# A change to a kernel

A Trainium2 kernel in raw Bass. Each change is traced through the code before it is run; then its result is given, and at the end why.

## The inputs

From the reference program:

~~~python
D_MODEL = 1024
BATCH = 1
SEQ = 512
DEPTH = 1
HEAD_DIM = 64
PLE_DIM = 256
RMS_EPS = 1e-6
DIL_HEADS = 8
DIL_PATTERNS = ((128, 1), (512, 4), (2048, 16))
DIL_BLOCK = 128
NSA_HEADS = 8
NSA_KV_HEADS = 2
CMP_BLOCK = 32
CMP_STRIDE = 16
CMP_HIDDEN = 256
SLC_BLOCK = 64
SLC_TOP_N = 16
SLC_FORCE = 1e9
WIN_SIZE = 512
WIN_BLOCK = 128
NSA_Q_CHUNK = 64
N_EXPERTS = 64
TOP_K = 8
N_GROUPS = 8
TOP_GROUPS = 4
EXPERT_HIDDEN = 256
SHARED_HIDDEN = 256
ROUTED_SCALE = 2.5
MOE_BLOCK = 256
A_WIDTH = DIL_HEADS * HEAD_DIM
B_WIDTH = NSA_HEADS * HEAD_DIM
KV_WIDTH = NSA_KV_HEADS * HEAD_DIM
IN_SIZES = (A_WIDTH, A_WIDTH, A_WIDTH, B_WIDTH, KV_WIDTH, KV_WIDTH, KV_WIDTH, KV_WIDTH, KV_WIDTH, KV_WIDTH, 3 * NSA_HEADS, D_MODEL, D_MODEL)
IN_COLS = sum(IN_SIZES)
kernel_name = "hybrid_dilated_nsa_moe_block"
~~~

The reference program's inputs, by name, type and shape:

~~~text
x: float32 [1, 512, 1024]
p: float32 [1, 1, 512, 256]
g_mix: float32 [1, 1024]
w_in: float32 [1, 1024, 4888]
cmp_pos_k: float32 [1, 32, 64]
cmp_w1_k: float32 [1, 2048, 256]
cmp_b1_k: float32 [1, 256]
cmp_w2_k: float32 [1, 256, 64]
cmp_pos_v: float32 [1, 32, 64]
cmp_w1_v: float32 [1, 2048, 256]
cmp_b1_v: float32 [1, 256]
cmp_w2_v: float32 [1, 256, 64]
w_branch_a: float32 [1, 512, 1024]
w_branch_b: float32 [1, 512, 1024]
w_out: float32 [1, 1024, 1024]
g_ffn: float32 [1, 1024]
w_router: float32 [1, 1024, 64]
router_bias: float32 [1, 64]
w_gate: float32 [1, 64, 1024, 256]
w_up: float32 [1, 64, 1024, 256]
w_down: float32 [1, 64, 256, 1024]
ws_gate: float32 [1, 1024, 256]
ws_up: float32 [1, 1024, 256]
ws_down: float32 [1, 256, 1024]
g_ple: float32 [1, 1024]
w_ple_gate: float32 [1, 1024, 1024]
w_ple: float32 [1, 256, 1024]
g_final: float32 [1024]
~~~

## The kernel

This version passes the check below. Parts that the changes do not touch are left out, as marked.

~~~python
from contextlib import ExitStack
import numpy as np
import concourse.bass as bass
from concourse import mybir
F32 = mybir.dt.float32
F32R = mybir.dt.float32r
I32 = mybir.dt.int32
BF16 = mybir.dt.bfloat16
ALU = mybir.AluOpType
ACT = mybir.ActivationFunctionType
AX_X = mybir.AxisListType.X
P = 128
S = 512
D = 1024
NT = S // P
KD = D // P
# ... lines 17 to 26 left out
COL_GB = COL_GA + D
# ... lines 28 to 40 left out
WORK = 6600
WORDS = 53200
PASSES = ((0, 0), (0, 1), (1, 0))
def constants():
# ... lines 45 to 59 left out
    parts = [
        ("ident", np.eye(P)),
# ... lines 62 to 79 left out
        ("nhalf", row([-0.5] * NT)),
    ]
    place, at = {}, 0
    for name, a in parts:
        place[name] = (at, a.shape[1])
        at += a.shape[1]
    return np.ascontiguousarray(np.concatenate([a for _, a in parts], axis=1).astype(np.float32)), place
def build(nc, a, dbg=None):
    dbg = dbg or {}
    place = constants()[1]
    ncst = sum(n for _, n in place.values())
    xn2_d = nc.dram_tensor("xn2_rows", (S, D), F32, kind="Internal").ap()
    rows_d = nc.dram_tensor("expert_rows", (S * 8, D), F32, kind="Internal").ap()
    ctx = ExitStack()
    with ctx:
# ... lines 95 to 100 left out
        def sem(name):
            return ctx.enter_context(nc.semaphore(name))
        H0 = (ncst + 7) // 8 * 8
        Y0 = H0 + NT * D
        G0 = Y0 + NT * D
# ... lines 106 to 111 left out
        cst = sb("cst", 0, [P, ncst])
        C = {k: cst[:, o:o + n] for k, (o, n) in place.items()}
        ident = C["ident"]
        h = sb("h", H0, [P, NT, D])
        y = sb("y", Y0, [P, NT, D])
        gateT = sb("gateT", G0, [P, 2 * KD, S])
        r1 = sb("r1", R0, [P, 6144])
        work = sb("work", K0, [P, WORK])
        small = sb("small", S0, [P, 640])
        x_hl = sb("x_hl", X0, [P, 2, KD, S], F32R)
# ... lines 122 to 124 left out
        s_gpk = sem("s_gpk")
        bank = [ps(f"bank{i}", [P, 512]) for i in range(8)]
# ... lines 127 to 136 left out
        s_rawp = [sem(f"s_rawp{i}") for i in range(5)]
        s_split = sem("s_split")
        s_w_hi = sem("s_w_hi")
# ... lines 140 to 191 left out
        def rest_of_piece(buf, slot):
            nc.gpsimd.tensor_tensor(w6_hl[:, slot, 1], raw_at[buf], w6_hl[:, slot, 0].bitcast(F32), ALU.subtract).then_inc(s_split, 1)
# ... lines 194 to 200 left out
                             a["w_branch_b"][0].rearrange("(g k p) n -> g p k n", g=2, p=DH)[g, :, :, cols]).then_inc(s_rawp[buf_of[n]], 16)
        def load_out_piece(sp, j):
            c = WO[j][0]
            load_piece(sp, WO_PIECE + j, chunks(a["w_out"][0])[:, :, c * P:(c + 1) * P])
        s_cst, s_ident, s_x, s_g = sem("s_cst"), sem("s_ident"), [sem(f"s_x{t}") for t in range(NT)], sem("s_g")
        w2 = r1[:, 5120:5504].rearrange("p (c n) -> p c n", c=2)
        b1c = small[:, 104:108]
        pos_rows = r1[0:32, 5504:5632]
        pos2, pos2x = small[:, 108:140], small[:, 448:480]
# ... lines 210 to 221 stand in the diff
        hTc = small[:, 188:436].rearrange("p (i c n) -> p i c n", i=2, c=2)
        rowsum = small[:, 140:148].rearrange("p (b i) -> p b i", b=4)
        minus_max = small[:, 148:156].rearrange("p (b i) -> p b i", b=4)
        coef = small[:, 156:164].rearrange("p (b i) -> p b i", b=4)
        c_max, c_sum, c_coef = (small[:, 188 + 8 * i:196 + 8 * i].rearrange("p (i t) -> p i t", i=2) for i in range(3))
        qT = work[:, 0:1024].rearrange("p (b n) -> p b n", b=2)
        kT = work[:, 1024:2560].rearrange("p (b n) -> p b n", b=3)
        pT = work[:, 3584:5632].rearrange("p (b i n) -> p b i n", b=2, i=2)
        bias_c = work[:, 5632:5880].rearrange("p (i t n) -> p i t n", i=2, t=NT)
        sc = h[:, 0:3, :].rearrange("p a b -> p (a b)").rearrange("p (b i n) -> p b i n", b=3, i=2)
        vv = [work[:, 2560:3584].rearrange("p (t n) -> p t n", t=NT), h[:, 3, :].rearrange("p (t n) -> p t n", t=NT)]
# ... lines 233 to 235 left out
        F = {n: sem("f_" + n) for n in "done evicted scored biased exped scaled transposed copied values y_out".split()}
        s_hid, s_gelu, s_cmp = sem("s_hid"), sem("s_gelu"), sem("s_cmp")
        s_w1, s_posT = sem("s_w1"), sem("s_posT")
        s_xagain = sem("s_xagain")
        s_hg = sem("s_head_gates")
        s_yhi, s_ylo, s_c = sem("s_y_hi"), sem("s_y_lo"), sem("s_c")
# ... lines 242 to 288 left out
        def values_of(u, j, i):
            if u["br"] is None:
                c = (u["pair"] % 2) * P + DH * i
                return vv[u["pair"] // 2][:, j, c:c + DH]
            c = (u["br"] - 1) * P + DH * i
            return vv[0][:, j, c:c + DH]
        def blocks_of(i, half):
            return y[:, 2 * i + half, 512:512 + 16 * NC].rearrange("p (t g n) -> p t g n", t=8, g=2)
        def n_of(u):
            return P * (u["qt"] + 1)
# ... lines 299 to 308 stand in the diff
                sp.dma_start(b1c[:, 2 * i:2 * i + 2], a["cmp_b1_" + n][0].rearrange("(c p) -> p c", p=P),
                             allow_slow_non_contiguous=True).then_inc(s_w2, 16)
                sp.dma_start(pos_rows[16 * i:16 * i + 16, :],
                             a["cmp_pos_" + n][0].rearrange("(t two) d -> t (two d)", two=2)).then_inc(s_pos, 16)
# ... lines 313 to 318 stand in the diff
            sp.dma_start(w1[0], a["cmp_w1_k"][0].rearrange("(t p) n -> p t n", p=P)).then_inc(s_w1, 16)
            sp.dma_start(w2[:, :, 0:DH], a["cmp_w2_k"][0].rearrange("(c p) n -> p c n", p=P)).then_inc(s_w2, 16)
            sp.dma_start(w2[:, :, DH:2 * DH], a["cmp_w2_k"][0].rearrange("(c p) n -> p c n", p=P)).then_inc(s_w2, 16)
            sp.dma_start(w2[:, :, 2 * DH:3 * DH], a["cmp_w2_v"][0].rearrange("(c p) n -> p c n", p=P)).then_inc(s_w2, 16)
            sp.dma_start(gpk[:, :], a["g_ple"][0].rearrange("(k p) -> p k", p=P), allow_slow_non_contiguous=True).then_inc(s_gpk, 16)
            load_columns(sp, 7)
            sp.dma_start(w1[1], a["cmp_w1_v"][0].rearrange("(t p) n -> p t n", p=P)).then_inc(s_w1, 16)
            for n in range(8, WM_PIECE):
                load_columns(sp, n)
            for m in range(KD):
                load_merge_piece(sp, m)
            sp.wait_ge(F["values"], NU)
            sp.dma_start(h[:, :, :], a["x"][0].rearrange("(t p) n -> p t n", p=P)).then_inc(s_xagain, 16)
# ... lines 332 to 339 stand in the diff
            for n in range(N_ACT_HI):
                pool.wait_ge(s_w_hi, n + 1)
                rest_of_piece(buf_of[n], slot_at[n])
            for n in range(N_ACT_HI, WM_PIECE):
                pool.wait_ge(s_rawp[buf_of[n]], landed[n])
                if freed_by[n] >= 0:
                    pool.wait_ge(F["done"], read_by[freed_by[n]])
                split_piece(pool, buf_of[n], slot_at[n])
            for m in range(5):
                n = WM_PIECE + m
                pool.wait_ge(s_rawp[buf_of[n]], landed[n])
                if SLOT_WM[m] < 5:
                    pool.wait_ge(F["done"], read_by[last_in[SLOT_WM[m]]])
                else:
# ... lines 354 to 362 stand in the diff
                        last.then_inc(s_tp, 1)
            def part(f, j):
                v = products[f]
                out = bank[BF[f % 2]]
                if j == 0 and f >= 2:
                    pe.wait_ge(F["evicted"], f - 1)
                if v[0] == "wide":
                    n = v[1]
                    if j == 0:
                        pe.wait_ge(s_split, n + 1)
                    for k in range(2 * j, 2 * j + 2):
                        if f == 0:
                            pe.wait_ge(s_lo, k + 1)
                        for i, (zx, zw) in enumerate(PASSES):
                            last = nc.tensor.matmul(out[:, :], w6_hl[:, slot_at[n], zw, k, :], x_hl[:, zx, k, :],
                                                    start=k + i == 0, stop=k == KD - 1 and i == 2)
                elif v[0] == "rows":
# ... lines 380 to 383 left out
                    for k in range(4 * (j % 2), 4 * (j % 2) + 4):
                        for i, (zx, zw) in enumerate(PASSES):
                            last = nc.tensor.matmul(out[:, (t % 2) * 256:(t % 2) * 256 + 256], x_hl[:, zx, k, t * P:(t + 1) * P],
                                                    w6_hl[:, slot_at[n]:slot_at[n] + 2, zw, k, :], start=k + i == 0, stop=k == KD - 1 and i == 2)
                else:
                    if j == 0:
                        pe.wait_ge(s_hg, 2)
                    for k in range(2 * j, 2 * j + 2):
                        for i, (zx, zw) in enumerate(PASSES):
                            last = nc.tensor.matmul(out[0:24, :], gn_hl[:, zw, k, :], x_hl[:, zx, k, :], start=k + i == 0, stop=k == KD - 1 and i == 2)
# ... lines 394 to 410 left out
            def turn(i):
                u = units[i]
                for hh in range(2):
# ... lines 414 to 416 left out
                    for j in range(NT if u["br"] == 0 else u["qt"] + 1):
                        if u["br"] == 0:
                            last = nc.tensor.transpose(bank[BT[hh]][0:NC, j * P:(j + 1) * P], sc[:, i % 3, hh, j * NC:(j + 1) * NC], ident)
                        else:
                            last = nc.tensor.transpose(bank[BT[hh]][:, j * P:(j + 1) * P], sc[:, i % 3, hh, j * P:(j + 1) * P], ident)
# ... lines 422 to 441 left out
            for f in range(N_FIRST):
                for j in range(4):
                    part(f, j)
                if f == 0:
                    pe.wait_ge(s_pos, 32)
                    pe.wait_ge(s_lo, KD)
                    nc.tensor.transpose(bank[BT[1]][:, 0:32], pos_rows, ident[0:32, 0:32]).then_inc(s_posT, 1)
            pe.wait_ge(F["evicted"], products.index(("gates",)) + 1)
            for t in range(NT):
                last = nc.tensor.transpose(bank[BT[0]][:, t * 24:(t + 1) * 24], gnT[:, t * P:(t + 1) * P], ident[0:24, 0:24])
# ... lines 452 to 478 left out
                    pe.wait_ge(s_cmp, 2)
                    pe.wait_ge(s_hg, 4)
                turn(i)
                for v in now[(len(now) + 1) // 2:]:
                    part(*v)
                if i:
                    values(i - 1)
            values(NU - 1)
        def front_vector(dve):
# ... lines 488 to 505 stand in the diff
                    for par in range(2):
                        for g in range(2):
                            src = slice(64 * g, 64 * g + 64)
                            pos = (pos2 if g == par else pos2x)[src, 16 * i + 8 * half:16 * i + 8 * half + 8]
                            last = nc.vector.tensor_tensor(blocks_of(i, half)[64 * par:64 * par + 64, :, g], raw_kv[src, par, :, half:half + NC],
                                                           pos.unsqueeze(2).to_broadcast([64, 8, NC]), ALU.add)
                return last
            def evict(f):
                v = products[f]
# ... lines 515 to 523 left out
                else:
# ... lines 525 to 527 left out
                    elif name[0] == "q":
# ... lines 529 to 531 left out
                        last = nc.vector.tensor_scalar(qT[:, p_ % 2], src[:, :], -(DH ** -0.5), None, ALU.mult)
# ... lines 533 to 540 left out
            def slope_of(p_, hh):
                if p_ < 4:
                    return C["slopes_a"][:, 2 * p_ + hh:2 * p_ + hh + 1]
                return C["slopes_b"][:, 4 * hh + p_ - 4:4 * hh + p_ - 3]
            def make_bias(p_):
                if p_ == 0:
                    dve.wait_ge(s_cst, 16)
                for hh in range(2):
                    nc.vector.scalar_tensor_tensor(out=bias[:, p_ % 2, hh, :], in0=C["dist"], scalar=slope_of(p_, hh),
                                                   in1=C["mdil" if p_ < 4 else "mfull"], op0=ALU.mult, op1=ALU.add)
            def make_compressed_bias(p_):
                for hh in range(2):
                    nc.vector.scalar_tensor_tensor(out=bias_c[:, hh].rearrange("p t n -> p (t n)"), in0=C["dcmp"],
                                                   scalar=slope_of(p_, hh), in1=C["mcmp"], op0=ALU.mult, op1=ALU.add)
            def add_bias(i):
# ... lines 556 to 559 left out
                if u["br"] == 0:
# ... lines 561 to 569 left out
                    nc.vector.tensor_tensor(s4, s4, c_max.unsqueeze(3).to_broadcast([P, 2, NT, NC]), ALU.subtract).then_inc(s_c, 1)
                    return
                for hh in range(2):
                    nc.vector.tensor_tensor_reduce(out=sc[:, i % 3, hh, 0:n_of(u)], in0=bank[BS[hh]][:, 0:n_of(u)],
                                                   in1=bias[:, u["pair"] % 2, hh, S - n_of(u):S], scale=1.0, scalar=0.1 * BIG, op0=ALU.add, op1=ALU.min,
                                                   accum_out=minus_max[:, i % 4, hh:hh + 1]).then_inc(F["biased"], 1)
            def scale(i):
# ... lines 577 to 579 left out
                if u["br"] == 0:
# ... lines 581 to 587 left out
                    nc.vector.tensor_tensor(c_coef, c_coef, g3[:, :, 0, :, u["pair"] - 4].rearrange("p t g -> p g t"), ALU.mult)
                    dve.drain()
                    for hh in range(2):
                        nc.vector.tensor_tensor(s4[:, hh], s4[:, hh], c_coef[:, hh].unsqueeze(2).to_broadcast([P, NT, NC]),
                                                ALU.mult).then_inc(F["scaled"], 1)
# ... lines 593 to 596 left out
                if u["br"]:
                    nc.vector.tensor_tensor(c, c, g3[:, u["qt"], u["br"], :, u["pair"] - 4], ALU.mult)
                    dve.drain()
                for hh in range(2):
                    nc.vector.tensor_scalar(sc[:, i % 3, hh, 0:n_of(u)], sc[:, i % 3, hh, 0:n_of(u)], c[:, hh:hh + 1], None, ALU.mult).then_inc(F["scaled"], 1)
# ... lines 602 to 606 left out
            for f in range(N_FIRST):
                if f == 2:
                    dve.wait_ge(s_hg, 1)
                    nc.vector.tensor_tensor(gn_hl[:, 1], gn_w, gn_hl[:, 0].bitcast(F32), ALU.subtract).then_inc(s_hg, 1)
# ... lines 611 to 620 left out
            scale(0)
            for i in range(NU):
                if i + 2 < NU:
                    add_bias(i + 2)
                if i + 1 < NU:
                    scale(i + 1)
# ... lines 627 to 632 left out
                    dve.drain()
                if i + 2 == last_unit[3] or (i + 2 < NU and units[i + 2]["br"] == 0 and units[i + 2]["pair"] < 7):
                    make_compressed_bias(units[i + 2]["pair"] + 1)
                    dve.drain()
            for k in range(KD):
                dve.wait_ge(s_yhi, k + 1)
                nc.vector.tensor_tensor(x_hl[:, 1, k, :], yT[:, k, :], x_hl[:, 0, k, :].bitcast(F32), ALU.subtract).then_inc(s_ylo, 1)
        def front_scalar(act):
            def round_first(n):
                act.wait_ge(s_rawp[buf_of[n]], landed[n])
# ... lines 643 to 653 stand in the diff
                round_first(n)
            act.wait_ge(s_hg, 3)
            nc.scalar.activation(gates, psv(BT[0], NT, 24), ACT.Sigmoid).then_inc(s_hg, 1)
            for i in range(2):
                act.wait_ge(s_hid, i + 1)
                act.wait_ge(s_w2, 80)
                for c in range(2):
                    nc.scalar.activation(hTc[:, i, c, :], bank[BV[i]][:, c * 64:c * 64 + 2 * NC], ACT.Gelu_apprx_tanh,
                                         bias=b1c[:, 2 * i + c:2 * i + c + 1]).then_inc(s_gelu, 1)
            def exps(i):
                u = units[i]
                if u["br"] == 0:
                    act.wait_ge(s_c, u["pair"] - 3)
                    for hh in range(2):
                        nc.scalar.activation(sc[:, i % 3, hh, 0:NT * NC], sc[:, i % 3, hh, 0:NT * NC], ACT.Exp, scale=-1.0).then_inc(F["exped"], 1)
                    return
                for hh in range(2):
                    act.wait_ge(F["biased"], 2 * i + hh + 1)
                    nc.scalar.activation(sc[:, i % 3, hh, 0:n_of(u)], sc[:, i % 3, hh, 0:n_of(u)], ACT.Exp, scale=-1.0,
                                         bias=minus_max[:, i % 4, hh:hh + 1], accum_out=rowsum[:, i % 4, hh:hh + 1]).then_inc(F["exped"], 1)
            def copies(i):
# ... lines 675 to 677 left out
                for hh in range(2):
                    act.wait_ge(F["transposed"], 2 * i + hh + 1)
                    rows, n = (slice(0, NC), S) if u["br"] == 0 else (slice(0, P), n_of(u))
                    nc.scalar.copy(pT[rows, i % 2, hh, 0:n], bank[BT[hh]][rows, 0:n]).then_inc(F["copied"], 1)
            exps(0)
            exps(1)
            for i in range(NU):
# ... lines 685 to 687 left out
                if i >= 2 and units[i - 2]["pair"] != units[i - 1]["pair"]:
                    p_ = units[i - 2]["pair"]
                    act.wait_ge(F["values"], last_unit[p_] + 1)
                    nc.scalar.copy(yT[:, p_, :], bank[BV[p_ % 2]][:, :]).then_inc(F["y_out"], 1)
            act.wait_ge(F["done"], NF)
            for k in range(KD - 1):
                nc.scalar.copy(x_hl[:, 0, k, :], yT[:, k, :]).then_inc(s_yhi, 1)
            act.wait_ge(F["values"], NU)
            nc.scalar.copy(yT[:, 7, :], bank[BV[1]][:, :]).then_inc(F["y_out"], 1)
            nc.scalar.copy(x_hl[:, 0, 7, :], bank[BV[1]][:, :]).then_inc(s_yhi, 1)
# ... lines 698 to 703 left out
        xpart = small[:, 96:104]
        at = [0]
        def wk(n, *dims):
            v = work[:, at[0]:at[0] + n]
# ... lines 708 to 740 left out
        slot_of, landed_at, before, holder = {}, {}, {}, {}
# ... lines 742 to 775 left out
        tile = C["slot"][:, 0:NOV]
# ... lines 777 to 780 left out
        shT = [sb(f"shared_hT{t}", o, [P, 2, P]) for t, o in enumerate((G0 + 7168, place["mfull"][0], place["mfull"][0] + 256, N0))]
        wsd = [sb("w_shared_down0", K0 + (at_moe + 7) // 8 * 8, [P, D]), sb("w_shared_down1", place["dist"][0], [P, D])]
        assert at_moe + 8 + D <= WORK - 3072
# ... lines 784 to 787 left out
        jcmp = sb("overflow_ends", place["dist"][0], [P, 16, NE])[:, :, :]
        beyond, novT = small[:, 128:384], small[:, 384:512]
        ovs, nov, oven, rank2, rank3 = (small[:, o:o + n] for o, n in ((512, NE), (576, NE), (128, NE), (192, NOV), (224, NOV)))
# ... lines 791 to 793 left out
        Wd = [sb(f"down{b}", o, [P, 2, D])[:, :, :] for b, o in enumerate(down_at)]
        osb_t = sb("rows_out", G0 + 6144, [P, 2, D])
        osb = [osb_t[:, b, :] for b in range(2)]
        xgT = sb("xgT", K0 + WORK - 1024, [P, KD, CAP])[:, :, :]
        xg_t = sb("xg", X0 + 18432, [P, 2, D])
        xg = [xg_t[:, b, :] for b in range(2)]
        cn = ("sig merged_pe merged mt_hi mt_lo wo_done h_done ms rr xn stored xt_done xt_dve xt_act r_done listing_pe listing_act listing_dve "
              "gu_done silu hid hT_pe hT dn_done dn_out tables").split()
        M = {n: sem("m_" + n) for n in cn}
        LISTING = {}
        for engine, done in (("pe", "counts maskT_pe wnT_pe sorted sorted_too pos_pe offs_pe"), ("act", "sco maskT wnT"),
                             ("dve", "mask wn cnt_sb perm smask order over_pe over")):
            for n, name in enumerate(done.split()):
                LISTING[name] = (M["listing_" + engine], n + 1)
        s_ws, s_wr, s_g2, s_wsd = sem("s_ws"), sem("s_wr"), sem("s_g2"), sem("s_wsd")
        s_raw = [sem(f"s_raw{b}") for b in range(NSLOT)]
        s_wd = [sem(f"s_wd{b}") for b in range(NSLOT)]
        xg_f = [sem(f"s_xg{b}") for b in range(2)]
        stored = [sem(f"s_stored{b}") for b in range(2)]
        dn = "oh list idx xt_pe x_in gu silu hid hT_pe hT dn o_dve o_act".split()
        E = {n: sem("e_" + n) for n in dn}
        s_xz = sem("s_xz")
# ... lines 816 to 822 left out
        def one_hot(dve, s):
# ... lines 824 to 831 left out
            for r, row, n, at_ in pieces:
                last = nc.vector.tensor_tensor(onehot[:, :, row:row + n], C["slot"][:, at_:at_ + n].unsqueeze(1).to_broadcast([P, NT, n]),
                                               posm[:, r, :].unsqueeze(2).to_broadcast([P, NT, n]), ALU.is_equal)
            last.then_inc(E["oh"], 1)
        def take_lists(dve, g, src):
# ... lines 837 to 844 left out
            nc.vector.scalar_tensor_tensor(out=dst[:, to], in0=place4[:, 0:n], scalar=8.0, in1=listed[:, 0:n, 2], op0=ALU.mult, op1=ALU.add)
# ... lines 846 to 858 left out
        def middle_sync(sp):
# ... lines 860 to 863 left out
            sp.dma_start(rb, a["router_bias"][0].partition_broadcast(P)).then_inc(s_wr, 16)
            sp.dma_start(gbc2, a["g_ffn"][0].partition_broadcast(P)).then_inc(s_g2, 16)
# ... lines 866 to 882 left out
        def middle_gpsimd(pool):
# ... lines 884 to 886 left out
            for t in range(NT):
                pool.wait_ge(M["ms"], t + 1)
                nc.gpsimd.tensor_tensor(xpart[:, 4 + t:5 + t], xpart[:, t:t + 1], C["nhalf"][:, 0:1], ALU.pow).then_inc(M["rr"], 1)
# ... lines 890 to 908 left out
        def middle_tensor(pe):
            for m in range(KD):
# ... lines 911 to 913 left out
                for i in range(2):
                    for k in range(4 * i, 4 * i + 4):
                        if m == 0:
                            pe.wait_ge(s_ylo, k + 1)
                        for j, (zx, zw) in enumerate(PASSES):
                            last = nc.tensor.matmul(bank[2 * (m % 4) + i][:, :], w6_hl[:, SLOT_OF[m], zw, k, :], x_hl[:, zx, k, :],
                                                    start=k % 4 + j == 0, stop=k % 4 == 3 and j == 2)
                last.then_inc(M["merged_pe"], 1)
            def out_proj(t, q):
                lo = (2, 4, 0, 2)[q]
                n = 0
                for k in range(KD):
                    if t == q == 0:
                        pe.wait_ge(M["mt_lo"], k + 1)
                    for zx, zw in PASSES:
                        last = nc.tensor.matmul(bank[t][:, (q % 2) * 256:(q % 2 + 1) * 256], x_hl[:, zx, k, t * P:(t + 1) * P],
# ... lines 930 to 932 left out
            def transpose_xn(t):
# ... lines 934 to 937 left out
                for k in range(KD):
                    last = nc.tensor.transpose(bank[4 + k // 4][:, (k % 4) * P:(k % 4 + 1) * P],
                                               y[:, t, k * P:(k + 1) * P], ident)
# ... lines 941 to 977 left out
            for t in range(NT):
                nc.tensor.matmul(bank[7][0:NE, 0:P], mask[:, t, :], C["ones"], start=t == 0, stop=t == NT - 1)
            for t in range(NT):
                last = nc.tensor.matmul(bank[7][:, 128:128 + NE], C["ones"], mask[:, t, :], start=t == 0, stop=t == NT - 1)
            last.then_inc(M["listing_pe"], 1)
            for t in range(NT):
                last = nc.tensor.transpose(bank[6][0:NE, t * P:(t + 1) * P], mask[:, t, :], ident)
            last.then_inc(M["listing_pe"], 1)
            pe.wait_ge(*LISTING["wn"])
            for t in range(NT):
                last = nc.tensor.transpose(bank[4][0:NE, t * P:(t + 1) * P], wn[:, t, :], ident)
# ... lines 989 to 993 left out
            nc.tensor.matmul(bank[7][0:1, 448:512], C["e_col"][0:NE, :], perm[0:NE, :], start=True, stop=True).then_inc(M["listing_pe"], 1)
# ... lines 995 to 1000 left out
            for t in range(NT):
                for v in range(t + 1):
                    last = nc.tensor.matmul(bank[6][:, t * NE:(t + 1) * NE], C["tri"] if v == t else C["ones"],
# ... lines 1004 to 1013 left out
            for t in range(NT):
                pe.wait_ge(M["hid"], t + 1)
                for c in range(2):
                    last = nc.tensor.transpose(bank[7 * (t // 2)][:, (t % 2) * 256 + c * P:(t % 2) * 256 + (c + 1) * P], shid[:, t, c * P:(c + 1) * P], ident)
# ... lines 1018 to 1023 left out
            nc.tensor.matmul(bank[4][:, 384:448], novT[0:NE, :], C["tri64"][0:NE, :], start=True, stop=True)
            nc.tensor.matmul(bank[4][:, 448:512], novT[0:NE, :], ident[0:NE, 0:NE], start=True, stop=True).then_inc(M["listing_pe"], 1)
        def middle_scalar(act):
            def round_piece(n):
                act.wait_ge(s_rawp[buf_of[n]], landed[n])
                nc.scalar.copy(w6_hl[:, SLOT_OF[n - WM_PIECE], 0], raw_at[buf_of[n]]).then_inc(s_w_hi, 1)
# ... lines 1030 to 1042 left out
            for k in range(KD):
                nc.scalar.copy(x_hl[:, 0, k, :], mT[:, k, :]).then_inc(M["mt_hi"], 1)
# ... lines 1045 to 1047 left out
            for t in range(NT):
                act.wait_ge(M["xt_done"], t + 1)
                nc.scalar.copy(xn2T[:, 4:8, t * P:(t + 1) * P], psv(5, 4, P)).then_inc(M["xt_act"], 1)
# ... lines 1051 to 1053 left out
            nc.scalar.copy(maskT[0:NE], bank[6][0:NE, :].rearrange("p (t n) -> p t n", t=NT)).then_inc(M["listing_act"], 1)
            act.wait_ge(*LISTING["wnT_pe"])
            nc.scalar.copy(wnT[0:NE], bank[4][0:NE, :].rearrange("p (t n) -> p t n", t=NT)).then_inc(M["listing_act"], 1)
# ... lines 1057 to 1059 left out
            for t in range(NT):
                act.wait_ge(M["hT_pe"], 2 * (t // 2) + 2)
                nc.scalar.copy(shT[t][:, :, :], bank[7 * (t // 2)][:, (t % 2) * 256:(t % 2) * 256 + 256].rearrange("p (c n) -> p c n", c=2)).then_inc(M["hT"], 1)
        def middle_vector(dve):
            for m in range(KD):
                dve.wait_ge(M["sig"], m + 1)
                dve.wait_ge(M["merged_pe"], m + 1)
                nc.vector.tensor_tensor(gateT[:, m, :], gateT[:, m, :], bank[2 * (m % 4)][:, :], ALU.mult)
                nc.vector.tensor_tensor(gateT[:, KD + m, :], gateT[:, KD + m, :], bank[2 * (m % 4) + 1][:, :], ALU.mult)
                dve.drain()
                nc.vector.tensor_tensor(mT[:, m, :], gateT[:, m, :], gateT[:, KD + m, :], ALU.add).then_inc(M["merged"], 1)
            for k in range(KD):
                dve.wait_ge(M["mt_hi"], k + 1)
                nc.vector.tensor_tensor(x_hl[:, 1, k, :], mT[:, k, :], x_hl[:, 0, k, :].bitcast(F32), ALU.subtract).then_inc(M["mt_lo"], 1)
# ... lines 1074 to 1078 left out
            for t in range(NT):
# ... lines 1080 to 1083 left out
                dve.wait_ge(M["rr"], t + 1)
                nc.vector.scalar_tensor_tensor(out=y[:, t, :], in0=h[:, t, :], scalar=xpart[:, 4 + t:5 + t], in1=gbc2,
                                               op0=ALU.mult, op1=ALU.mult).then_inc(M["xn"], 1)
                dve.wait_ge(M["xt_done"], t + 1)
                nc.vector.tensor_copy(xn2T[:, 0:4, t * P:(t + 1) * P], psv(4, 4, P)).then_inc(M["xt_dve"], 1)
            nc.vector.tensor_copy(tokw[:, :, :, 0], C["tok_a"].unsqueeze(1).to_broadcast([P, NE, NT]))
            nc.vector.tensor_copy(tokw[:, :, :, 1], C["tok_b"].unsqueeze(1).to_broadcast([P, NE, NT]))
# ... lines 1091 to 1102 left out
            before = C["before8"].rearrange("p (a b) -> p a b", a=NG).unsqueeze(1).to_broadcast([P, NT, NG, NG])
# ... lines 1104 to 1106 left out
            nc.vector.tensor_tensor(pair2, pair2, before, ALU.mult)
# ... lines 1108 to 1114 left out
            nc.vector.tensor_scalar(gneg, gm, 1.0, BIG, ALU.subtract, ALU.mult)
            each = lambda v: v.rearrange("p t g -> p (t g)").unsqueeze(2).to_broadcast([P, NT * NG, 8])
            flat8 = lambda v: v.rearrange("p t (g e) -> p (t g) e", g=NG)
            nc.vector.tensor_tensor(flat8(selm), flat8(sel), each(gm), ALU.mult)
# ... lines 1119 to 1129 left out
            nc.vector.tensor_tensor(wn, sco, mask, ALU.mult)
# ... lines 1131 to 1135 left out
            nc.vector.tensor_scalar(wsum, wsum, ROUTED_SCALE, None, ALU.mult)
            dve.drain()
            nc.vector.tensor_tensor(wn, wn, wsum.unsqueeze(2).to_broadcast([P, NT, NE]), ALU.mult).then_inc(M["listing_dve"], 1)
            dve.wait_ge(*LISTING["counts"])
            nc.vector.scalar_tensor_tensor(out=keys[0:NE], in0=bank[7][0:NE, 128:128 + NE], scalar=float(NE), in1=C["key_row"][0:NE],
                                           op0=ALU.mult, op1=ALU.add)
            nc.vector.scalar_tensor_tensor(out=own_key[0:NE], in0=bank[7][0:NE, 0:1], scalar=float(NE), in1=C["key_col"][0:NE],
                                           op0=ALU.mult, op1=ALU.add)
            nc.vector.tensor_copy(cnt_sb[0:NE, :], bank[7][0:NE, 0:P]).then_inc(M["listing_dve"], 1)
            dve.drain()
            nc.vector.scalar_tensor_tensor(out=above[0:NE], in0=keys[0:NE], scalar=own_key[0:NE], in1=C["ones"][0:NE, 0:NE],
                                           op0=ALU.is_gt, op1=ALU.mult)
# ... lines 1148 to 1150 left out
            nc.vector.tensor_scalar(perm[0:NE], C["slot"][0:NE, 0:NE], my_rank[0:NE], None, ALU.is_equal).then_inc(M["listing_dve"], 1)
# ... lines 1152 to 1156 left out
            for c in range(3):
# ... lines 1158 to 1160 left out
                if c < 2:
                    nc.vector.tensor_tensor(wn, left, part_c, ALU.subtract)
# ... lines 1163 to 1170 left out
            nc.vector.tensor_scalar(tokw[:, :, :, 2].rearrange("p e t -> p t e"), src, 1.0, None, ALU.subtract)
# ... lines 1172 to 1174 left out
            nc.vector.tensor_tensor(rep, pos1, smask, ALU.mult)
            dve.drain()
            nc.vector.tensor_scalar(posm.rearrange("p e t -> p t e"), rep, 1.0, None, ALU.subtract)
            dve.drain()
            for s in range(4):
                one_hot(dve, s)
                if s == 0:
                    nc.vector.tensor_scalar(beyond[0:NE, 0:P], bank[5][0:NE, 256:256 + P], C["cap_col"][0:NE], None, ALU.subtract).then_inc(M["listing_dve"], 1)
            take_lists(dve, 0, bank[4][:, 256:256 + 4 * LIST])
            for t in range(NT):
                dve.wait_ge(M["silu"], t + 1)
                nc.vector.tensor_tensor(shid[:, t, :], shid[:, t, :], bank[t][:, EH:2 * EH], ALU.mult).then_inc(M["hid"], 1)
# ... lines 1187 to 1205 left out
        def tables_before(dve, g):
# ... lines 1207 to 1214 left out
            nc.vector.tensor_tensor(cmp_, cmp_, nov.unsqueeze(1).to_broadcast([P, n, NE]), ALU.mult)
# ... lines 1216 to 1218 left out
        def tables_of_rows(dve):
            nc.vector.tensor_scalar(etab, rank2, float(NE - 1), None, ALU.min)
            nc.vector.tensor_tensor(rank3, tile, rank3, ALU.subtract)
            nc.vector.tensor_scalar(q128, rank2, float(NFULL + 2 * NTRIO), 32.0, ALU.is_lt, ALU.mult)
            nc.vector.tensor_scalar(rank2, rank2, float(NFULL), 32.0, ALU.is_lt, ALU.mult)
# ... lines 1224 to 1226 left out
            nc.vector.scalar_tensor_tensor(out=q128, in0=rank3, scalar=float(CAP), in1=q128, op0=ALU.mult, op1=ALU.add)
# ... lines 1228 to 1233 left out
        emb = sb("emb", gu6[5], [P, NT, D])
        x3 = [sb(f"x3_{b}", o, [P, 2, KD, P], F32R) for b, o in enumerate((down6[5], gu6[0]))]
        sigt = [sb("sig_ple0", gu6[0] + 2048, [P, D]), sb("sig_ple1", place["mdil"][0], [P, D])]
        early = sb("ple_early", gu6[0], [P, 4, D])
        prow = early[:, 0, :].rearrange("p (t n) -> p t n", t=NT)
        wpl = [early[:, 1, :], early[:, 2, :]]
        gfin = early[:, 3, :]
        junk = sb("squares", place["dist"][0], [P, D])[:, :]
        pTt = junk.rearrange("p (c n) -> p c n", c=2)
        wg_at = [gu6[2] + D * k for k in range(4)] + [down6[2] + D * k for k in range(2)] + [gu6[1] + D * k for k in range(2)]
        wg_in = [sb("w_gate_ple0", gu6[2], [P, 4, D]), sb("w_gate_ple4", down6[2], [P, 2, D]), sb("w_gate_ple6", gu6[1], [P, 2, D])]
        wg_raw = [wg_in[0][:, k, :] for k in range(4)] + [wg_in[1][:, k, :] for k in range(2)] + [wg_in[2][:, k, :] for k in range(2)]
        wg_lo = [sb(f"w_gate_lo{k}", o, [P, D], F32R)[:, :] for k, o in enumerate(wg_at)]
        hi_at = [gu6[3] + D * k for k in range(4)] + [down6[3] + D * k for k in range(2)] + [gu6[1] + D * (2 + k) for k in range(2)]
        wg_hi = [sb(f"w_gate_hi{k}", o, [P, D], F32R)[:, :] for k, o in enumerate(hi_at)]
        ring = [sb(f"rows{b}", o, [P, 4, D]) for b, o in enumerate((gu6[4], X0 + 16384, K0 + WORK - 4096, G0 + 4096))]
        x_last = last_step[load_order[NE - 5]]
# ... lines 1251 to 1257 stand in the diff
        part = small[:, 96:112]
        half_sums = small[:, 112:128]
        WG_ORDER = (6, 7, 0, 1, 2, 3, 4, 5)
        def rest_of_gate(n):
            k = WG_ORDER[n]
            nc.vector.wait_ge(T["w_hi"], n + 1)
            nc.vector.scalar_tensor_tensor(out=wg_lo[k], in0=wg_raw[k], scalar=gpk[:, k:k + 1], in1=wg_hi[k].bitcast(F32),
                                           op0=ALU.mult, op1=ALU.subtract).then_inc(T["w_lo"], 1)
        def gathered_transposes(half, src, s):
            rows = src.rearrange("q (p k) -> q k p", k=KD)
            for k in range(4 * half, 4 * half + 4):
                last = nc.tensor.transpose(bank[BX[half]][:, (k % 4) * P:(k % 4 + 1) * P], rows[:, k, :], ident)
# ... lines 1270 to 1277 left out
        def hidden_transposes(s):
            rows = hid.rearrange("q (p c) -> q c p", c=2)
            for c in range(2):
                last = nc.tensor.transpose(bank[BT2][:, c * P:(c + 1) * P], rows[:, c, :], ident)
# ... lines 1282 to 1296 left out
        def experts_sync(sp):
# ... lines 1298 to 1308 left out
                load_gate_up(sp, expert[x], load_order[x])
                load_down(sp, expert[x], load_order[x])
            for _, _, x, what in loads:
                r = load_order[x]
                if what == "gate_up":
                    number(x)
                    sp.wait_ge(E["gu"], last_step[before[r]] + 1)
                    load_gate_up(sp, expert[x], r)
                else:
                    sp.wait_ge(E["dn"], last_step[before[r]] + 1)
# ... lines 1319 to 1325 stand in the diff
            sp.wait_ge(E["gu"], x_of[NE - 4] + 1)
            for g, k, n in ((2, 6, 2), (0, 0, 4), (1, 4, 2)):
                if g == 1:
                    sp.wait_ge(E["dn"], x_of[NE - 4] + 1)
                sp.dma_start(wg_in[g][:, :, :], w_gate_ple[:, k:k + n]).then_inc(s_wg[g], 16)
            sp.dma_start(gfin, a["g_final"].partition_broadcast(P)).then_inc(s_gp, 16)
        def experts_gpsimd(pool):
            def scatter(s):
                pool.wait_ge(E["o_dve"], s + 1)
                pool.wait_ge(E["o_act"], s + 1)
# ... lines 1336 to 1343 left out
        def experts_tensor(pe):
# ... lines 1345 to 1364 left out
            for s in range(NS):
# ... lines 1366 to 1369 left out
                now = lists_in.get(s, [s + LEAD] if s + LEAD < NS else [])
                for n in now[:-2]:
                    list_rows(n)
                gate_up_products(s)
                for n in now[-2:-1]:
                    list_rows(n)
                if s + 1 < NS:
                    move_rows(s + 1)
                for n in now[-1:]:
                    list_rows(n)
# ... lines 1380 to 1386 stand in the diff
                    last.then_inc(T["turned"], 1)
                if s:
                    down(s - 1)
                pe.wait_ge(E["hid"], s + 1)
                hidden_transposes(E)
            down(NS - 1)
        def experts_vector(dve):
            def rows_in(s):
                dve.wait_ge(E["xt_pe"], 2 * s + 2)
                nc.vector.tensor_copy(xgT[:, 4:8, :], psv(BX[1], 4, P)).then_inc(E["x_in"], 1)
            def rows_out(s):
# ... lines 1398 to 1400 left out
                nc.vector.tensor_scalar(osb[s % 2][:, 0:512], bank[BO[0]][:, :], wts[:, s:s + 1], None, ALU.mult).then_inc(E["o_dve"], 1)
            rows_in(0)
            for s in range(NS):
# ... lines 1404 to 1409 left out
                nc.vector.tensor_tensor(hid, sg, bank[BH][:, EH:2 * EH], ALU.mult).then_inc(E["hid"], 1)
# ... lines 1411 to 1426 left out
        def experts_scalar(act):
            def rows_in(s):
                act.wait_ge(E["xt_pe"], 2 * s + 1)
                nc.scalar.copy(xgT[:, 0:4, :], psv(BX[0], 4, P)).then_inc(E["x_in"], 1)
            def rows_out(s):
# ... lines 1432 to 1434 left out
                nc.scalar.activation(osb[s % 2][:, 512:1024], bank[BO[1]][:, :], ACT.Copy, scale=wts[:, s:s + 1]).then_inc(E["o_act"], 1)
            def round_gate(k):
                act.wait_ge(s_wg[2 if k >= 6 else k // 4], 16)
                nc.scalar.activation(wg_hi[k], wg_raw[k], ACT.Copy, scale=gpk[:, k:k + 1]).then_inc(T["w_hi"], 1)
            rows_in(0)
            for s in range(NS):
# ... lines 1441 to 1447 left out
                nc.scalar.copy(hT, psv(BT2, 2, P)).then_inc(E["hT"], 1)
# ... lines 1449 to 1453 left out
            for c in range(2):
                nc.scalar.copy(pTt[:, c, :], bank[BX[c]][:, :]).then_inc(T["turned_sb"], 1)
# ... lines 1456 to 1459 left out
        V = {n: sem("v_" + n) for n in "oh list idx xg xt_pe xt_dve gate_up gu silu hid hT_pe hT down dn o_act stored".split()}
        s_tick2, s_tick3, s_tick5 = sem("s_tick2"), sem("s_tick3"), sem("s_tick5")
# ... lines 1462 to 1523 left out
        def overflow_vector(dve):
            dve.wait_ge(M["tables"], 2)
            more = dve.value_load(ntot[0:1, 0:1], min_val=0, max_val=NOV)
            with dve.If(more > 0):
# ... lines 1528 to 1530 left out
                with dve.Fori(0, more) as j:
                    r = dve.value_load(etab[0:1, bass.ds(j, 1)], min_val=0, max_val=NE - 1)
                    nc.vector.tensor_scalar(slotq, C["slot"], q128[:, bass.ds(j, 1)], None, ALU.add)
# ... lines 1534 to 1544 left out
                    nc.vector.scalar_tensor_tensor(out=dst_v, in0=place1[:, 0:1], scalar=8.0, in1=listed1[:, 2:3], op0=ALU.mult, op1=ALU.add)
# ... lines 1546 to 1551 left out
                    nc.vector.tensor_tensor(hid, hid, bank[BH][:, EH:2 * EH], ALU.mult).then_inc(V["hid"], 1)
# ... lines 1553 to 1555 left out
                    for half in range(2):
                        last = nc.vector.tensor_scalar(osb[0][:, 512 * half:512 * half + 512], bank[BO[half]][:, :], w_v, None, ALU.mult)
# ... lines 1558 to 1570 left out
        def tail_sync(sp):
# ... lines 1572 to 1585 left out
            for t in range(NT):
                sp.wait_ge(T["out"], t + 1)
                sp.dma_start(a["out"][0, t * P:(t + 1) * P, :], h[:, t, :]).then_inc(s_out, 16)
            sp.wait_ge(s_out, 16 * NT)
        def tail_gpsimd(pool):
            def root(t, o, name):
                pool.wait_ge(T["ss" + name], 2 * t + 2)
                nc.gpsimd.tensor_tensor(part[:, o + t:o + t + 1], half_sums[:, o + 2 * t:o + 2 * t + 1], half_sums[:, o + 2 * t + 1:o + 2 * t + 2], ALU.add)
                pool.drain()
                nc.gpsimd.tensor_scalar(part[:, o + t:o + t + 1], part[:, o + t:o + t + 1], EPS, None, ALU.add)
                pool.drain()
                nc.gpsimd.tensor_tensor(part[:, o + 4 + t:o + 5 + t], part[:, o + t:o + t + 1], C["nhalf"][:, 0:1], ALU.pow).then_inc(T["rr" + name], 1)
            for t in range(NT):
                root(t, 0, "")
            for t in range(NT):
                root(t, 8, "2")
        def tail_tensor(pe):
# ... lines 1603 to 1608 stand in the diff
                        last = nc.tensor.matmul(bank[BE[t][i]][:, :], pTt[:, c, t * P:(t + 1) * P], wpl[c][:, i * 512:(i + 1) * 512],
                                                start=c == 0, stop=c == 1)
                    last.then_inc(T["mm"], 1)
            def turn_tile(t):
                pe.wait_ge(T["took"], 2 * t + 2)
                if t < 2:
                    pe.wait_ge(T["emb"], 2 + 4 * t)
                for half in range(2):
                    for k in range(4):
                        c = (4 * half + k) * P
                        last = nc.tensor.transpose(bank[BX3[t % 2][half]][:, k * P:(k + 1) * P], h[:, t, c:c + P], ident)
# ... lines 1620 to 1642 left out
        def tail_scalar(act):
            for t in range(NT):
                for i in range(2):
                    act.wait_ge(T["mm"], 2 * t + i + 1)
                    nc.scalar.copy(emb[:, t, i * 512:(i + 1) * 512], bank[BE[t][i]][:, :]).then_inc(T["emb"], 1)
            nc.scalar.activation(half_sums[:, 15:16], half_sums[:, 14:15], ACT.Sigmoid)
            def halves(t):
                if t >= 2:
                    act.wait_ge(T["mm"], 8 + 2 * (t - 1))
                for half in range(2):
                    act.wait_ge(T["turned"], 1 + 2 * t + half + 1)
                    nc.scalar.copy(x3[t % 2][:, 0, 4 * half:4 * half + 4, :], psv(BX3[t % 2][half], 4, P)).then_inc(T["x_hi"], 1)
            def squares(t, name, o):
                for half in range(2):
# ... lines 1657 to 1659 left out
                    nc.scalar.activation(junk[:, 0:512], h[:, t, 512 * half:512 * half + 512], ACT.Square, scale=D ** -0.5,
                                         accum_out=half_sums[:, o + 2 * t + half:o + 2 * t + half + 1]).then_inc(T[name], 1)
            def sigmoids(t, halves_of=(0, 1)):
                act.wait_ge(T["rr"], t + 1)
                for i in halves_of:
# ... lines 1665 to 1667 left out
                    nc.scalar.activation(sigt[t % 2][:, i * 512:(i + 1) * 512], bank[BG[t % 2][i]][:, :], ACT.Sigmoid, scale=part[:, 4 + t:5 + t]).then_inc(T["sig"], 1)
# ... lines 1669 to 1685 left out
        def tail_vector(dve):
# ... lines 1687 to 1707 left out
            def rests(t):
                for half in range(2):
                    dve.wait_ge(T["x_hi"], 2 * t + half + 1)
                    ks = slice(4 * half, 4 * half + 4)
                    nc.vector.tensor_tensor(x3[t % 2][:, 1, ks, :], psv(BX3[t % 2][half], 4, P), x3[t % 2][:, 0, ks, :].bitcast(F32), ALU.subtract).then_inc(T["x_lo"], 1)
            def gated(t):
                for i in range(2):
                    cols = slice(i * 512, (i + 1) * 512)
                    dve.wait_ge(T["sig"], 2 * t + i + 1)
                    nc.vector.tensor_tensor(emb[:, t, cols], emb[:, t, cols], sigt[t % 2][:, cols], ALU.mult).then_inc(T["gated"], 1)
                    dve.drain()
                    nc.vector.tensor_tensor(h[:, t, cols], h[:, t, cols], emb[:, t, cols], ALU.add).then_inc(T["h3"], 1)
            def finish(t):
                dve.wait_ge(T["rr2"], t + 1)
                nc.vector.scalar_tensor_tensor(out=h[:, t, :], in0=h[:, t, :], scalar=part[:, 12 + t:13 + t], in1=gfin,
                                               op0=ALU.mult, op1=ALU.mult).then_inc(T["out"], 1)
            for n in range(2, KD):
                rest_of_gate(n)
            dve.wait_ge(s_gp, 16)
# ... lines 1727 to 1779 left out
_INS = ["x", "p", "g_mix", "w_in", "cmp_pos_k", "cmp_w1_k", "cmp_b1_k", "cmp_w2_k", "cmp_pos_v", "cmp_w1_v", "cmp_b1_v",
        "cmp_w2_v", "w_branch_a", "w_branch_b", "w_out", "g_ffn", "w_router", "router_bias", "w_gate", "w_up", "w_down",
        "ws_gate", "ws_up", "ws_down", "g_ple", "w_ple_gate", "w_ple", "g_final"]
def kernel(**inputs):
# ... lines 1784 to 1789 left out
    a["out"] = nc.dram_tensor("out_0", (1, S, D), F32, kind="ExternalOutput").ap()
# ... lines 1791 to 1793 left out
~~~

## The check

Each version is built for the chip and then run in the instruction-level simulator with its race detector on. The run must end, and the outputs must be finite and agree with the reference within bounds. A version can fail by a data race, a semaphore race, a deadlock, NaN or inf, wrong values, a read of memory that it has not written, or a refusal by the build. The simulator fills memory that was never written with NaN and refuses most reads of bytes that still belong to an earlier tile. The race detector takes semaphore waits and drains, with what follows from them, as order. Queue order serves between TensorE's matmuls and transposes, except in the row-tile case below; on another engine it does not order a compute instruction's write after an earlier compute instruction's read, whatever the distance. It also counts as data races, when nothing orders them, two engines on one PSUM bank and 32-partition quadrant, reads included; two matmuls from different row tiles of one tiling mode into one bank and quadrant; and two Pool instructions in which different Q7 cores both read or both write the same 16 partitions, the cores being counted from each operand's start partition. A wait on an engine's compute instruction covers its earlier compute instructions. Most reads of SBUF or PSUM bytes last written under another tensor's name are refused, padding included.

## Change 1, to the kernel above

~~~diff
--- before.py
+++ after.py
@@ -210,12 +210,12 @@
         gn_w = work[:, 5880:6072].rearrange("p (k n) -> p k n", k=KD)
         s_gn, s_w2, s_pos = sem("s_gn"), sem("s_w2"), sem("s_pos")
         gates = small[:, 0:96].rearrange("p (t n) -> p t n", t=NT)
-        gbc = work[:, 0:D]
+        g_rows, g_col = work[0:KD, 0:P], small[:, 436:436 + KD]
         ms, rr = small[:, 96:100], small[:, 100:104]
         def norm_sums(dve, t, src, junk, msum):
             return nc.vector.tensor_tensor_reduce(out=junk, in0=src, in1=src, scale=1.0 / D, scalar=EPS,
                                                   op0=ALU.mult, op1=ALU.add, accum_out=msum[:, t:t + 1])
-        s_ms, s_rr, s_xn, s_tp, s_hi, s_lo = map(sem, "s_ms s_rr s_xn s_tp s_x_hi s_x_lo".split())
+        s_ms, s_rr, s_xn, s_tp, s_hi, s_lo, s_gT = map(sem, "s_ms s_rr s_xn s_tp s_x_hi s_x_lo s_g_turned".split())
         w1 = [gateT[:, KD * i:KD * i + KD, :].rearrange("p a b -> p (a b)").rearrange("p (t n) -> p t n", t=16) for i in range(2)]
         vc_sb = small[:, 480:608]
         kcT = small[:, 608:640]
@@ -299,10 +299,8 @@
         def front_sync(sp):
             for t in range(NT):
                 sp.dma_start(h[:, t, :], a["x"][0, t * P:(t + 1) * P, :]).then_inc(s_x[t], 16)
-                if t == 0:
+                if t == 1:
                     sp.dma_start(cst[:, 0:P], a["cst"][:, 0:P]).then_inc(s_ident, 16)
-                    o = place["nhalf"][0]
-                    sp.dma_start(cst[:, o:o + NT], a["cst"][:, o:o + NT]).then_inc(s_ident, 16)
             for n in range(2):
                 load_columns(sp, n)
             for i, n in enumerate("kv"):
@@ -313,6 +311,7 @@
             for n in range(2, 5):
                 load_columns(sp, n)
             sp.dma_start(gn_w, w_in[:, :, COL_GN:COL_GN + 24]).then_inc(s_gn, 16)
+            o = place["nhalf"][0]
             sp.dma_start(cst[:, P:o], a["cst"][:, P:o]).then_inc(s_cst, 16)
             for n in range(5, 7):
                 load_columns(sp, n)
@@ -332,8 +331,9 @@
             for j in range(2):
                 load_out_piece(sp, j)
         def front_gpsimd(pool):
-            pool.dma_start(gbc, a["g_mix"][0].partition_broadcast(P)).then_inc(s_g, 16)
-            pool.wait_ge(s_ident, 32)
+            pool.dma_start(g_rows, a["g_mix"][0].rearrange("(k p) -> k p", p=P)).then_inc(s_g, 16)
+            nc.gpsimd.memset(C["nhalf"], -0.5)
+            pool.drain()
             for t in range(NT):
                 pool.wait_ge(s_ms, t + 1)
                 nc.gpsimd.tensor_tensor(rr[:, t:t + 1], ms[:, t:t + 1], C["nhalf"][:, 0:1], ALU.pow).then_inc(s_rr, 1)
@@ -354,9 +354,13 @@
                     pool.wait_ge(F["biased"], 2 * NU)
                 split_piece(pool, buf_of[n], SLOT_WM[m])
         def front_tensor(pe):
-            pe.wait_ge(s_ident, 32)
+            pe.wait_ge(s_ident, 16)
+            pe.wait_ge(s_g, 16)
+            nc.tensor.transpose(bank[KD - 1][:, 3 * P:3 * P + KD], g_rows, ident[0:KD, 0:KD]).then_inc(s_gT, 1)
             for t in range(NT):
                 pe.wait_ge(s_xn, t + 1)
+                if t == NT - 1:
+                    pe.wait_ge(s_gT, 2)
                 for k in range(KD):
                     last = nc.tensor.transpose(bank[k][:, t * P:(t + 1) * P], y[:, t, k * P:(k + 1) * P], ident)
                     if t == NT - 1:
@@ -488,18 +492,13 @@
             for t in range(NT):
                 dve.wait_ge(s_x[t], 16)
                 norm_sums(dve, t, h[:, t, :], y[:, t, :], ms).then_inc(s_ms, 1)
-                if t:
-                    if t == 1:
-                        dve.wait_ge(s_g, 16)
-                    dve.wait_ge(s_rr, t)
-                    nc.vector.scalar_tensor_tensor(out=y[:, t - 1, :], in0=h[:, t - 1, :], scalar=rr[:, t - 1:t], in1=gbc,
-                                                   op0=ALU.mult, op1=ALU.mult).then_inc(s_xn, 1)
-            dve.wait_ge(s_rr, NT)
-            nc.vector.scalar_tensor_tensor(out=y[:, NT - 1, :], in0=h[:, NT - 1, :], scalar=rr[:, NT - 1:NT], in1=gbc,
-                                           op0=ALU.mult, op1=ALU.mult).then_inc(s_xn, 1)
+                if t == 1:
+                    dve.wait_ge(s_gT, 1)
+                    nc.vector.tensor_copy(g_col, bank[KD - 1][:, 3 * P:3 * P + KD]).then_inc(s_gT, 1)
             for k in range(KD):
                 dve.wait_ge(s_hi, k + 1)
-                nc.vector.tensor_tensor(x_hl[:, 1, k, :], bank[k][:, :], x_hl[:, 0, k, :].bitcast(F32), ALU.subtract).then_inc(s_lo, 1)
+                nc.vector.scalar_tensor_tensor(out=x_hl[:, 1, k, :], in0=bank[k][:, :], scalar=g_col[:, k:k + 1], in1=x_hl[:, 0, k, :].bitcast(F32),
+                                               op0=ALU.mult, op1=ALU.subtract).then_inc(s_lo, 1)
             def compress_blocks(i):
                 raw_kv = bank[BF[i]][:, :].rearrange("p (n t two) -> p two t n", t=8, two=2)
                 for half in range(2):
@@ -643,11 +642,17 @@
                 if freed_by[n] >= 0:
                     act.wait_ge(F["done"], read_by[freed_by[n]])
                 nc.scalar.copy(w6_hl[:, slot_at[n], 0], raw_at[buf_of[n]]).then_inc(s_w_hi, 1)
-            for n in range(2):
-                round_first(n)
+            for t in range(NT):
+                if t == NT - 1:
+                    round_first(0)
+                act.wait_ge(s_rr, t + 1)
+                nc.scalar.activation(y[:, t, :], h[:, t, :], ACT.Copy, scale=rr[:, t:t + 1]).then_inc(s_xn, 1)
+            act.wait_ge(s_gT, 2)
             for k in range(KD):
                 act.wait_ge(s_tp, k + 1)
-                nc.scalar.copy(x_hl[:, 0, k, :], bank[k][:, :]).then_inc(s_hi, 1)
+                nc.scalar.activation(x_hl[:, 0, k, :], bank[k][:, :], ACT.Copy, scale=g_col[:, k:k + 1]).then_inc(s_hi, 1)
+                if k == 1:
+                    round_first(1)
             act.wait_ge(s_gn, 16)
             nc.scalar.copy(gn_hl[:, 0], gn_w).then_inc(s_hg, 1)
             for n in range(2, N_ACT_HI):
@@ -1251,7 +1256,7 @@
         assert x_last == last_step[load_order[NE - 4]] == NS - 3 and last_step[load_order[NE - 3]] == NS - 2
         assert at_moe <= WORK - 4096
         T = {n: sem("t_" + n) for n in "turned turned_sb w_hi w_lo mm emb took x_hi x_lo ss rr sig gated h3 ss2 rr2 out".split()}
-        s_p, s_gp, s_out = sem("s_p"), sem("s_gp"), sem("s_out")
+        s_p, s_prow, s_gp, s_out = sem("s_p"), sem("s_prow"), sem("s_gp"), sem("s_out")
         s_wg = [sem(f"s_wg{k}") for k in range(3)]
         s_quarter = [sem(f"t_quarter{q}") for q in range(4)]
         s_rows = [sem(f"t_rows{b}") for b in range(4)]
@@ -1319,7 +1324,7 @@
                     load_down(sp, expert[x], r)
             x_of = {x: last_step[r] for x, r in enumerate(load_order)}
             sp.wait_ge(E["gu"], x_of[NE - 6] + 1)
-            sp.dma_start(prow, a["p"][0, 0].rearrange("(t p) n -> p t n", p=P)).then_inc(s_p, 16)
+            sp.dma_start(prow, a["p"][0, 0].rearrange("(t p) n -> p t n", p=P)).then_inc(s_prow, 16)
             for c in range(2):
                 sp.dma_start(wpl[c], a["w_ple"][0].rearrange("(c p) n -> p c n", p=P)[:, c]).then_inc(s_p, 16)
             w_gate_ple = chunks(a["w_ple_gate"][0])
@@ -1380,7 +1385,7 @@
                 for v in shared_in.get(s, []):
                     shared_down(pe, *v)
                 if s == NS - 1:
-                    pe.wait_ge(s_p, 48)
+                    pe.wait_ge(s_prow, 16)
                     for c in range(2):
                         for t in range(NT):
                             last = nc.tensor.transpose(bank[BX[c]][:, t * P:(t + 1) * P], prow[:, t, c * P:(c + 1) * P], ident)
@@ -1603,6 +1608,7 @@
             pe.wait_ge(T["turned_sb"], 2)
             pe.wait_ge(E["o_dve"], NS)
             pe.wait_ge(E["o_act"], NS)
+            pe.wait_ge(s_p, 32)
             for t in range(NT):
                 for i in range(2):
                     for c in range(2):
~~~

### Trace

1. The hunks in order.
- Names: `gbc` (work 0:1024) goes. `g_rows = work[0:KD, 0:P]`, `g_col = small[:, 436:444]` and semaphore `s_gT` come.
- front_sync: the `ident` load moves after x tile 1, and the `nhalf` load and its 16 on `s_ident` are removed. `o` is now set before the `s_cst` load.
- front_gpsimd: an [8,128] load of `g_mix`, then a memset of `nhalf` and a drain, replace the broadcast and the wait for 32.
- front_tensor: waits on `s_ident` 16 and `s_g` 16, a transpose into `bank[7][:, 384:392]`, and a wait `s_gT` 2 at t=3.
- front_vector: the normalised y writes go. A copy of bank 7 columns to `g_col` comes after `norm_sums(1)`. The low part becomes bank*g - hi.
- front_scalar: it now writes y = h*rr and applies g when rounding. `round_first` 0 and 1 are interleaved.
- PLE part: `s_prow` splits off `s_p`. The PE waits become `s_prow` 16 and, in tail_tensor, `s_p` 32.

2. Does `g_col` fall on live bytes of `small`? `hTc` is 188:436, `pos2x` starts at 448 and `vc_sb` at 480. `g_col` is 436:444, so it fits between them. The other alias of `small` that covers these columns, `novT` at 384:512, belongs to the middle phase. All are views of one tensor `small`, so no name changes hands.

3. Is `g_rows` written before it is read, and who overwrites it? The Pool DMA gives `s_g` 16, and PE waits for 16 before the transpose. The source `"(k p) -> k p"` of 1024 values is [8,128], contiguous per row. The later writer is `qT` in DVE's `evict`, which follows projection matmuls on the same PE queue as the transpose. Those matmuls also need `s_lo`, so the transpose is long complete.

4. Is the transpose legal? The input is [8,128], the identity `ident[0:8, 0:8]`, the output [128,8] in fp32. The output is 32 bytes inside bank 7. `ident` is columns 0:128 of `cst`, loaded with `s_ident` 16, the only increment printed on that semaphore. Shapes agree.

5. Does `nhalf` hold the right value? `row([-0.5] * NT)` equals the memset value. The `s_cst` DMA covers P:o and stops short of it. A drain separates the memset from the first `pow`. The bytes carry the name `cst` and are written before use.

6. ACT now writes y while DVE used y as junk. For t=0: `norm_sums(0)` writes y[:,0], giving `s_ms` 1; Pool gives `s_rr` 1; ACT waits `s_rr` 1 and writes y[:,0]. The chain orders write after write, and t=3 has the same chain with 4. `activation(..., ACT.Copy, scale=pointer)` is a form also used in `rows_out`, and scale is a per-partition operand by the Trainium skill's ScalarE page. PE waits `s_xn` t+1, raised by ACT once per tile.

7. Can the new waits form a cycle? DVE after `norm_sums(1)` waits `s_gT` 1. PE raises it after two DMAs only, before any `s_xn` wait. PE at t=3 waits `s_gT` 2, which the DVE copy gives with no need of PE's tiles. ACT at t=3 runs `round_first(0)` first, which needs a loaded piece from SP. Pool finishes its four `pow` before waiting on `s_w_hi`. No cycle shows; the guard inside `round_first` for pieces 0 and 1 depends on `freed_by`, whose definition is left out.

8. Now bank 7 itself. PE issues the g transpose into bank 7 columns 384:392, then goes on to the tile loop:
`pe.wait_ge(s_xn, t + 1)`, and only for t=3 `pe.wait_ge(s_gT, 2)`.
In every tile, k=7 writes `bank[7][:, t*128:(t+1)*128]`. Meanwhile DVE executes `nc.vector.tensor_copy(g_col, bank[KD - 1][:, 3 * P:3 * P + KD])`, a read of bank 7 on all four quadrants. The columns are disjoint for t=0,1,2, but the bank and quadrants are the same. Is the copy ordered with each tile's k=7 transpose?

9. Tile 0: PE needs `s_xn` 1, from ACT after `s_rr` 1, from Pool after `s_ms` 1, from DVE's `norm_sums(0)`. That chain says nothing of the copy, which sits after `norm_sums(1)`. In the other direction the copy waits `s_gT` 1, which PE raises before tile 0. So the tile 0 transpose and the copy are unordered either way.

10. Tile 1: PE needs `s_xn` 2, back to `s_ms` 2 on `norm_sums(1)`. The copy comes right after that instruction on DVE, so again nothing covers it. Tile 2: `s_xn` 3 leads back to `s_ms` 3 on `norm_sums(2)`, a DVE instruction after the copy, and a wait on it covers the earlier ones. Tile 2 is therefore ordered, and tile 3 too through `s_gT` 2. The wait at t=3 protects the overwritten columns but not the bank for tiles 0 and 1.

11. Does the disjointness of columns help? The Trainium skill's PSUM page says that a TensorE write and a VectorE read in one bank and quadrant collide whichever bytes are touched, and asks for a guard by bank and quadrant. The check counts the pair as a data race. This holds for t=0, k=7 and t=1, k=7 against the copy.

12. The `has_written` bits: transposes into bank 7 at other columns may clear bits, but the g columns keep their data, so the value of `g_col` is right as long as no collision occurs.

13. The low part: `in0=bank[k]`, scalar `g_col`, `in1` hi: one PSUM tensor input, one SBUF tensor input and an SBUF scalar, all starting at partition 0. `g_col` reaches ACT by `s_gT` 2, and DVE by `s_hi`, raised by ACT after that wait. ACT reads bank k before `s_hi`, DVE after. Arithmetic is (h*rr)*g in place of h*rr*g, the same up to rounding.

14. PLE: `prow` alone raises `s_prow` 16, and PE transposes only `prow` at s=NS-1. Two `wpl` loads raise `s_p` to 32, and the tail matmuls wait 32 before reading them. Any other wait on `s_p` would lie in left-out lines; none is printed.

15. Weighing: addresses, counts and operands hold up elsewhere. The DVE copy out of bank 7, unordered with PE's transposes for tiles 0 and 1, comes early in the run and depends on absent edges rather than values. The forecast is a data race of the PSUM bank kind.

Verdict before the run: it fails with a data race (chance of passing: 6 in 100).

### Result

The version failed with a data race.

~~~text
PsumBankConflict: PSUM bank conflict (core 0): PE WRITE(bank7) and the earlier DVE READ(bank7) both use PSUM bank 7, partitions 0-31, and nothing orders them: the earlier instruction is DVE instruction #5 and engine PE is only synchronized with DVE instructions through #2.
Prior Instruction I-8897 : DVE TensorCopy wait:S[s_g_turned]>=1 out=[dt.float32@sb_small_55_set+436:[[640, 128], [1, 8]]] in=[dt.float32@bank7_set+384:[[512, 128], [1, 8]]]  update:S[s_g_turned]++1
Current Instruction I-2245 :  PE Matmult out=[dt.float32@bank7_set:[[512, 128], [1, 128]]] in=[dt.float32@sb_cst_49_set:[[2519, 128], [1, 128]], dt.float32@sb_y_51_set+896:[[4096, 128], [1, 128]]] start_tensor_calc=True stop_tensor_calc=True is_transpose=True tile_size=(128, 128) tile_position=(0, 0) 
Prior Instruction Traceback:
  File 
~~~

## Trying a fix

Steps 8 to 10 found it: DVE instruction #5, I-8897, reads `bank7` at +384, and I-2245 is tile 0's k=7 transpose, PE knowing DVE only through #2. PE needs `s_gT` 2 before its first tile write of bank 7, which covers tile 1 too.

~~~diff
--- before.py
+++ after.py
@@ -360,7 +360,7 @@
             for t in range(NT):
                 pe.wait_ge(s_xn, t + 1)
-                if t == NT - 1:
-                    pe.wait_ge(s_gT, 2)
                 for k in range(KD):
+                    if t == 0 and k == KD - 1:
+                        pe.wait_ge(s_gT, 2)
                     last = nc.tensor.transpose(bank[k][:, t * P:(t + 1) * P], y[:, t, k * P:(k + 1) * P], ident)
                     if t == NT - 1:
~~~

The second `s_gT` increment comes from the copy itself, so every tile transpose into bank 7 now follows that read, and the old t=3 wait is subsumed. No cycle arises: the copy needs x tile 1 and `s_gT` 1, which PE raises before any tile. The count stays 2. The remaining risk is a second fault in left-out lines, such as another wait on `s_ident` or `s_p`; it looks small. Chance of passing: 88 in 100.

The patched version passed the check.

The pass confirms the cause and the order that the moved wait supplies; the patched version was not run on a chip. The patch cures the fault and keeps the whole change. It holds tile 0's k=7 transpose, and by PE queue order all of tile 1's transposes, until the copy is done; tile 1 needs `norm_sums(1)` through `s_ms` 2 anyway, but before the patch it did not need the copy. By the printed code, a copy placed before `norm_sums(0)` would be covered by `s_xn` 1; that was not run.

## Why change 1 failed

The rule is in the check's statement and the Trainium skill's PSUM page: two engines may not use one bank and quadrant together, even at disjoint columns. Before the change, g came by DMA broadcast, and DVE's printed read of bank 7 in this phase waited for ACT's `s_hi` 8, behind PE's last tile transpose. A chip is exposed too: the page reports a collision error and wrong read data when such accesses overlap. Whether they overlap in this kernel was not tested on a chip.

The trace in hindsight. The forecast of the trace was right, and steps 8 to 10 decided it. The message shows the tile 0 pair; the tile 1 pair is the same fault, and PE queue order behind the moved wait closes it as well. Step 7 rested on left-out lines, the definition of `freed_by` behind the guard of pieces 0 and 1, and step 14 left open other waits on `s_p`. The patched version passed with both parts unchanged, which settles these doubts for the simulator.

To carry over. When a small result is parked in spare columns of a PSUM bank and another engine reads it out, check that every access by a different engine to the same bank and quadrants is ordered with that read, not only the write that reuses its columns.
